# A change to a kernel

A Trainium2 kernel in raw Bass. Each change is traced through the code before it is run; then its result is given, and at the end why.

## The inputs

From the reference program:

~~~python
D_MODEL = 1024
BATCH = 1
SEQ = 512
DEPTH = 1
EPS = 1e-6
GLA_HEADS = 4
GLA_DK = 64
GLA_DV = 128
GLA_GATE_RANK = 16
GLA_TAU = 16.0
GLA_CHUNK = 64
DSA_HEADS = 8
DSA_Q_RANK = 256
DSA_KV_RANK = 128
DSA_HEAD_DIM = 64
DSA_V_DIM = 64
IDX_HEADS = 8
IDX_DIM = 32
DSA_TOPK_MAX = 256
Q_BLOCK = 128
MLSTM_HEADS = 4
MLSTM_DQK = 64
MLSTM_DV = 128
MLSTM_CONV = 4
MLSTM_CHUNK = 64
N_EXPERTS = 64
TOP_K = 6
N_GROUPS = 8
TOPK_GROUPS = 4
EXPERT_FF = 256
SHARED_FF = 256
ROUTED_SCALE = 2.5
TOKEN_BLOCK = 128
GLA_QK = GLA_HEADS * GLA_DK
GLA_V = GLA_HEADS * GLA_DV
DSA_V = DSA_HEADS * DSA_V_DIM
MLSTM_QK = MLSTM_HEADS * MLSTM_DQK
MLSTM_V = MLSTM_HEADS * MLSTM_DV
IN_SIZES = (GLA_QK, GLA_QK, GLA_V, GLA_V, GLA_GATE_RANK,
            DSA_Q_RANK, DSA_KV_RANK, IDX_DIM, IDX_HEADS,
            MLSTM_QK, MLSTM_QK, MLSTM_V, MLSTM_HEADS, MLSTM_HEADS, MLSTM_V,
            3 * D_MODEL)
N_IN = sum(IN_SIZES)
kernel_name = 'hybrid_gla_dsa_mlstm_moe'
~~~

The reference program's inputs, by name, type and shape:

~~~text
x: float32 [1, 512, 1024]
c: float32 [1, 1024]
ada_w: float32 [1, 1024, 6144]
ada_b: float32 [1, 6144]
norm_mix: float32 [1, 1024]
norm_ffn: float32 [1, 1024]
w_in: float32 [1, 1024, 6592]
gla_w_a2: float32 [1, 16, 256]
gla_b_a: float32 [1, 256]
gla_norm: float32 [1, 512]
dsa_norm_q: float32 [1, 256]
dsa_norm_kv: float32 [1, 128]
dsa_w_uq: float32 [1, 256, 8, 64]
dsa_w_uk: float32 [1, 128, 8, 64]
dsa_w_uv: float32 [1, 128, 8, 64]
dsa_w_qi: float32 [1, 256, 8, 32]
mlstm_conv: float32 [1, 4, 512]
mlstm_b_i: float32 [1, 4]
mlstm_b_f: float32 [1, 4]
mlstm_norm: float32 [1, 512]
w_up_a: float32 [1, 512, 1024]
w_up_b: float32 [1, 512, 1024]
w_up_c: float32 [1, 512, 1024]
w_o: float32 [1, 1024, 1024]
router_w: float32 [1, 1024, 64]
router_bias: float32 [1, 64]
exp_w_gate: float32 [1, 64, 1024, 256]
exp_w_up: float32 [1, 64, 1024, 256]
exp_w_down: float32 [1, 64, 256, 1024]
sh_w_gate: float32 [1, 1024, 256]
sh_w_up: float32 [1, 1024, 256]
sh_w_down: float32 [1, 256, 1024]
norm_final: float32 [1024]
~~~

## The kernel

This version passes the check below. Parts that the changes do not touch are left out, as marked.

~~~python
from contextlib import ExitStack
import numpy as np
import concourse.bass as bass
from concourse import mybir
F32 = mybir.dt.float32
F32R = mybir.dt.float32r
I32 = mybir.dt.int32
U32 = mybir.dt.uint32
ALU = mybir.AluOpType
ACT = mybir.ActivationFunctionType
AX = mybir.AxisListType.X
P = 128
BANKS = 8
# ... lines 14 to 112 left out
def hybrid_kernel(nc, a, out):
    T, D = a["x"].shape[1:]
    TT, KT = T // P, D // P
# ... lines 116 to 119 left out
    WIDE, NARROW = 128, 64
    COLS = 50
# ... lines 122 to 126 left out
    with ctx:
        sems = {}
        def sem(name):
            if name not in sems:
                sems[name] = ctx.enter_context(nc.semaphore(name))
            return sems[name]
        def sb(name, shape, dt=F32):
            return ctx.enter_context(nc.sbuf_tensor(name, shape, dt))
# ... lines 135 to 139 left out
        bank = [ctx.enter_context(nc.psum_tensor(f"bank{i}", [P, 512], F32)) for i in range(BANKS)]
# ... lines 141 to 151 left out
        before = sb("before", [P, P])
# ... lines 153 to 157 left out
        stat = sb("stat", [P, 16])
# ... lines 159 to 224 left out
        rb0 = Region(oT[1][:].rearrange("p a b -> p (a b)"), 0, 2048)
        craw, kidxT = rb0.take(3, T), rb0.take(T)
        Dm, ckr, w_uv = rb.take(TT, T), rb.take(TT, P), rb.take(T)
        distv = rb.take(896)
        rb1 = Region(arena, rb.at, END)
        qTb = rb1.take(4, T)
        sqB = arena[:, END - 3 * T:END].rearrange("p (k t) -> p k t", t=T)
        rsB = [sqB[:, 0, :], sqB[:, 2, :]]
        assert rc.at <= 20352 and END - 3 * T >= 20864
        w_uq, w_uk, ukT = rb1.take(2, T), rb1.take(T), rb1.take(4, P)
        w_qi = arena[:, 20352:20864].rearrange("p (k n) -> p k n", k=2)
        rl = [rb1.take(T) for _ in range(2)]
        I_s = rb1.take(T)
        selm = craw[:, 0, :].bitcast(I32)
        act_two = sb("act_two", [P, T])
        top8 = sb("top8", [P, 8])
        rb2 = Region(arena, rb.at, END)
        Pn, PT, olT = rb2.take(8, T), rb2.take(TT, T), rb2.take(8, T)
        L = [qiT[:, b, :] for b in range(2)]
        rbE = Region(arena, 19328, END)
        sgateE, upE, accE = rbE.take(2, T), rbE.take(2, T), rbE.take(2, T)
        nmax, psum = sb("nmax", [P, 8]), sb("psum", [P, 8])
        modB = arena[:, 18432:22528].rearrange("p (a b) -> p a b", a=4)
        mT = arena[:, 14336:18432].rearrange("p (a b) -> p a b", a=8)
        rm = Region(arena, 0, 14336)
        oT_hi = [arenap[:, 2048 * b:2048 * b + 2048].rearrange("p (a b) -> p a b", a=4) for b in range(3)]
        oT_lo = oTp
        rm.at = 6144
        nffn = rm.take(D)
        sgate = [rm.take(T) for _ in range(2)]
        mtmp = [rm.take(T) for _ in range(2)]
        cond_merge = [rm.take(T) for _ in range(2)]
        mT_hi = arenap[:, rm.at:rm.at + 4096].rearrange("p (a b) -> p a b", a=8)
        mT_lo = arenap[:, 14336:18432].rearrange("p (a b) -> p a b", a=8)
        wtmp = arena[:, 5632:6144]
        rm = Region(arena, 0, 6144)
        h2 = rm.take(TT, D)
        sqx = rm.take(D)
        re = Region(arena, 0, 14336)
        ringf = ring[:].rearrange("p s n -> p (s n)")
        rw_ = Region(ringf, 0, 12288)
        w_at = [None, None]
        for b in (1, 0):
            w_at[b] = rw_.at
            rw_.at += 6144
        def pieces(t, at):
            return [t[:, at + 2048 * k:at + 2048 * k + 2048] for k in range(3)]
# ... lines 272 to 278 stand in the diff
        rx = Region(arena, 14336, 18432)
        xg = [rx.take(D) for _ in range(2)]
        ys = [rx.take(D) for _ in range(2)]
        xe_hi, xe_lo = (t[:].rearrange("p a b -> p (a b)")[:, 0:D] for t in (oTp[0], oTp[2]))
        xe = oT[0][:].rearrange("p a b -> p (a b)")[:, D:D + 8 * NARROW].rearrange("p (j t) -> p j t", j=8)
        ro = Region(oT[1][:].rearrange("p a b -> p (a b)"), 0, 2048)
        sge = [ro.take(FF) for _ in range(2)]
        acte = [ro.take(FF) for _ in range(2)]
        rp = Region(oTp[1][:].rearrange("p a b -> p (a b)"), ro.at, 2048)
        ae = ro.take(2, NARROW)
        rp.at = ro.at
        ae_hi, ae_lo = rp.take(2, P, dt=F32R), rp.take(2, P, dt=F32R)
        rr = Region(oT[2][:].rearrange("p a b -> p (a b)"), 0, 2048)
        score, selr, mall = rr.take(TT, E), rr.take(TT, E), rr.take(TT, E)
        rk = Region(arena, 6144, 12288)
        onehot, picked = rk.take(TT, TOPK, E), rk.take(TT, TOPK, E)
        gtop = rk.take(TT * GROUPS, 8)
        gsc, gm8, gm4, gmask, em8, em6 = (rk.take(TT, 8) for _ in range(6))
        eidx, slotA = rk.take(TT, 8, dt=U32), rk.take(TT, E)
        wsum = rk.take(TT)
        nwide, nnarrow, base_w, base_n, col_n = (rr.take(E) for _ in range(5))
        ends = rr.take(2 * E)
        limits = [rr.take(2 * E) for _ in range(2)]
        nsteps, unit_counts, half_steps = rr.take(8), rr.take(2 * E), rr.take(E)
        rbias = sb("rbias", [P, E])
        wk = sb("wk", [P, TT, 8])
        slotf, sloti = rk.take(TT, TOPK), rk.take(3, TT, TOPK, dt=I32)
        placef = rk.take(2, TT, TOPK)
        assert rk.at <= 10240
        row1 = sb("row1", [P, TT, TOPK])
        LISTS = 2 * COLS
        toks, rows_y, absent = (sb(n, [P, LISTS], I32) for n in ("toks", "rows_y", "absent"))
        is_row = [arena[:, at:at + TOPK * P].rearrange("p (k r) -> p k r", k=TOPK) for at in (16384, 17152)]
        is_unit = [v.rearrange("p (k u) -> p k u", k=TOPK)
                   for v in (arena[:, 13312:13312 + TOPK * LISTS], arena[:, 10240:10240 + TOPK * LISTS])]
        ucolf = sb("ucolf", [P, 2])
        ucmp = sb("ucmp", [P, 2 * COLS])
        uexp = sb("uexp", [1, 2 * COLS], I32)
        npair = sb("npair", [1, 1], I32)
        tok_of = [sb(f"tok_of{b}", [P, 1], I32) for b in range(2)]
        row_of = [sb(f"row_of{b}", [P, 1], I32) for b in range(2)]
        eall = sb("eall", [P, TT, 8])
        sgS = [oT[1][:, 2 + m, :] for m in range(2)]
        actS = [small, act_two]
        yk = [[t[:, at + D * k:at + D * k + D] for k in range(TOPK)] for t, at in ((arena, 0), (arena, 6144), (ringf, 0))]
        yk += [[ringf[:, 10240 + D * k:10240 + D * k + D] for k in range(2)]
# ... lines 325 to 404 left out
        def done(eng, name):
            n = number[name]
            eng.wait_ge(sem("products_done"), n + 1)
            return bank[n % BANKS]
# ... lines 409 to 424 left out
        def _(sp):
# ... lines 426 to 428 left out
            for name, n in (("down_used", 1), ("y_read", 2)):
# ... lines 430 to 506 left out
            sp.dma_start(nfin, a["norm_final"].rearrange("(o d) -> o d", o=1).to_broadcast([P, D])).then_inc(sem("extra_loaded"), 16)
            sp.wait_ge(sem("table_ready"), 1)
            more = sp.value_load(npair[0:1, 0:1], min_val=1, max_val=COLS - 2)
# ... lines 510 to 529 left out
            with sp.Fori(0, more) as i:
# ... lines 531 to 535 left out
                sp.wait_ge(sem("down_used"), 2 * i + 1)
# ... lines 537 to 543 left out
            e = expert(1, more)
            sp.wait_ge(sem("down_used"), 2 * more + 1)
            load_piece(e, 1, 2)
            sp.wait_ge(sem("gu_used"), 4 * more + 1)
            sp.dma_start(w_shd, a["sh_w_down"][0].rearrange("(p m) n -> p m n", m=2)).then_inc(sem("extra_loaded"), 16)
            for b in range(2):
                sp.wait_ge(sem(f"y_stored{b}"), 16 * more + 32)
# ... lines 551 to 554 left out
            for i in range(TT):
                sp.wait_ge(sem("out_ready"), i + 1)
# ... lines 557 to 559 left out
        def _(pool):
            g = nc.gpsimd
            chain = [0]
            def link(ins):
                chain[0] += 1
                ins.then_inc(sem("pool_chain"), 1)
                pool.wait_ge(sem("pool_chain"), chain[0])
# ... lines 567 to 590 left out
            link(g.memset(stat[:], 0.0))
# ... lines 592 to 642 left out
            pool.wait_ge(sem("table_ready"), 1)
            more = pool.value_load(npair[0:1, 0:1], min_val=1, max_val=COLS - 2)
            def gather(b, rows=None):
                n = (WIDE, NARROW)[b]
                pool.sem_inc(sem("gathers_begun"), 1)
                g.indirect_dma_start(out=xg[b][0:n], out_offset=None, in_=h_dram[:, :],
                                     in_offset=bass.IndirectOffsetOnAxis(ap=rows[0:n] if rows is not None else tok_of[b][0:n, 0:1], axis=0),
                                     bounds_check=T - 1, oob_is_err=False).then_inc(sem(f"xg_loaded{b}"), 16)
            for b in range(2):
                n = (WIDE, NARROW)[b]
                g.indirect_dma_start(out=y_dram[:, :], out_offset=bass.IndirectOffsetOnAxis(ap=row_of[b][0:n, 0:1], axis=0),
                                     in_=xg[b][0:n], in_offset=None, bounds_check=T * TOPK - 1, oob_is_err=False
                                     ).then_inc(sem(f"y_stored{b}"), 16)
            def copy_list(dst, lists, u, n):
                g.tensor_copy(dst[:, :], lists[:, bass.ds(u, 1)]).then_inc(sem("list_copied"), 1)
                pool.wait_ge(sem("list_copied"), n)
            pool.wait_ge(sem("rows_stored"), 16 * TT)
            pool.wait_ge(sem("lists_ready"), 1)
            for b in range(2):
                gather(b, toks[:, COLS * b:COLS * b + 1])
            def scatter(b, i, stored, n):
                rows = (WIDE, NARROW)[b]
                pool.wait_ge(sem(f"y_stored{b}"), stored)
                copy_list(row_of[b], rows_y, i + COLS * b, n)
                pool.wait_ge(sem("y_read"), 4 * i + 2 * b + 4)
                pool.sem_inc(sem("gathers_begun"), 1)
                g.indirect_dma_start(out=y_dram[:, :], out_offset=bass.IndirectOffsetOnAxis(ap=row_of[b][0:rows, 0:1], axis=0),
                                     in_=ys[b][0:rows], in_offset=None, bounds_check=T * TOPK - 1, oob_is_err=False
                                     ).then_inc(sem(f"y_stored{b}"), 16)
            pool.wait_ge(sem("turned"), 2)
            copy_list(tok_of[0], toks, 1, 1)
            gather(0)
            pool.wait_ge(sem("turned"), 3)
            copy_list(tok_of[1], toks, COLS + 1, 2)
            gather(1)
            with pool.Fori(0, more) as i:
                pool.wait_ge(sem("turned"), 3 * i + 5)
                copy_list(tok_of[0], toks, i + 2, 4 * i + 3)
                gather(0)
                scatter(0, i, 16 * i + 16, 4 * i + 4)
                pool.wait_ge(sem("turned"), 3 * i + 6)
                copy_list(tok_of[1], toks, i + COLS + 2, 4 * i + 5)
                gather(1)
                scatter(1, i, 16 * i + 16, 4 * i + 6)
            for b in range(2):
                scatter(b, more, 16 * more + 16, 4 * more + 3 + b)
# ... lines 689 to 695 stand in the diff
        def _(pe):
            mm = nc.tensor.matmul
            nxt = [0]
            def begin(name):
                n = nxt[0]
                assert products[n][0] == name, (products[n][0], name)
                nxt[0] += 1
                if n >= BANKS:
                    _, s, v = products[n - BANKS]
                    pe.wait_ge(sem(s), v)
                return bank[n % BANKS]
            def end(ins):
                ins.then_inc(sem("products_done"), 1)
            def column_sums(name, c, sums):
                b = begin(name)
                pe.wait_ge(sem("cond_ready"), c + 1)
                for m in range(4):
                    ins = mm(b[:, m:m + 1], sums[:, tile_cols(m)], groups[:, 0:1], start=True, stop=True)
                end(ins)
            def condition(name, halves):
                b = begin(name)
                for h in range(2):
                    w = halves(h)
                    for q in range(4):
                        k = 4 * h + q
                        ins = mm(b[32 * q:32 * q + 32, :], cs[:, k:k + 1].to_broadcast([P, 32]), w[:, q, :],
                                 start=(h == 0), stop=(h == 1))
                end(ins)
            def further_condition(c):
                def halves(h):
                    loaded(pe, f"adr{c}{h}")
                    return ring_view(f"adr{c}{h}", 0, 4, 512)
                condition(f"pb{c}", halves)
            def turn_rows(j):
                b = begin(f"xT{j}")
                for i in range(TT):
                    ins = nc.tensor.transpose(b[:, tile_cols(i)], xn[:, i, tile_cols(j)], ident[:, :])
                end(ins)
            pe.wait_ge(sem("cs_ready"), 1)
            pe.wait_ge(sem("ada_loaded0"), 32)
            def first_condition(c):
                if c:
                    pe.wait_ge(sem(f"ada_loaded{c % 3}"), (32, 16, 16, 48)[c])
                condition(f"pa{c}", lambda h: adaw[c % 3][:, 4 * h:4 * h + 4, :])
            def first_sums(c):
                column_sums(f"mc{c}", c, cond0[c % 2])
# ... lines 742 to 1072 left out
            def reserve(name):
                n = number[name]
                pe.wait_ge(sem(products[n - BANKS][1]), products[n - BANKS][2])
                return bank[n % BANKS]
# ... lines 1077 to 1119 left out
                pe.wait_ge(sem(s), v)
            pe.wait_ge(sem("table_ready"), 1)
            more = pe.value_load(npair[0:1, 0:1], min_val=1, max_val=COLS - 2)
            def turn(half):
                rows = xg[0].rearrange("t (p j) -> t j p", j=8)
                for q in range(4):
                    ins = nc.tensor.transpose(bank[half][:, tile_cols(q)], rows[:, 4 * half + q, :], ident[:, :])
                ins.then_inc(sem("turned"), 1)
            def turn_narrow():
                rows = xg[1][0:NARROW].rearrange("t (p j) -> t j p", j=8)
                for j in range(8):
                    ins = nc.tensor.transpose(bank[7][:, NARROW * j:NARROW * j + NARROW], rows[:, j, :], ident[0:NARROW, 0:NARROW])
                ins.then_inc(sem("turned"), 1)
            def gate_up(i):
                out_gu = bank[2][:, :].rearrange("p (g f) -> p g f", g=2)
                for k in range(2):
                    hi, lo = (w[k].rearrange("p (g j f) -> p g j f", g=2, j=4) for w in (w_hi, w_lo))
                    pe.wait_ge(sem("xe_hi_ready"), 3 * i + k + 1)
                    pe.wait_ge(sem("xe_lo_ready"), 2 * i + k + 1)
                    pe.wait_ge(sem("gu_hi_ready"), 2 * i + k + 1)
                    for j in range(4):
                        for x_, t in enumerate((xe_hi, xe_lo)):
                            mm(out_gu, t[:, tile_cols(4 * k + j)], hi[:, :, j, :],
                               start=(k == 0 and j == 0 and x_ == 0), stop=False)
                    pe.wait_ge(sem("gu_lo_ready"), 2 * i + k + 1)
                    for j in range(4):
                        ins = mm(out_gu, xe_hi[:, tile_cols(4 * k + j)], lo[:, :, j, :], start=False,
                                 stop=(k == 1 and j == 3))
                    ins.then_inc(sem("gu_used"), 1)
            def gate_up_narrow(i):
                pe.wait_ge(sem("xe_hi_ready"), 3 * i + 3)
                for k in range(2):
                    w = w_raw[1][k].rearrange("p (g j f) -> p g j f", g=2, j=4)
                    pe.wait_ge(sem(f"w_loaded1{k}"), 32 * i + 32)
                    for j in range(4):
                        for h in range(2):
                            r_ = slice(NARROW * h, NARROW * h + NARROW)
                            ins = mm(bank[3][r_, 0:FF].rearrange("p (g f) -> p g f", g=2), xe[:, 4 * k + j, :],
                                     w[:, :, j, tile_cols(h)], start=(k == 0 and j == 0), stop=(k == 1 and j == 3))
                    ins.then_inc(sem("gu_used"), 1)
            def act_turn(i):
                pe.wait_ge(sem("acte_ready"), 2 * i + 1)
                rows = acte[0].rearrange("t (p m) -> t m p", m=2)
                for m in range(2):
                    ins = nc.tensor.transpose(bank[6][:, tile_cols(m)], rows[:, m, :], ident[:, :])
                ins.then_inc(sem("acte_turned"), 1)
# ... lines 1166 to 1182 stand in the diff
                pe.wait_ge(sem("down_hi_ready"), i + 1)
                pe.wait_ge(sem("down_lo_ready"), i + 1)
                pe.wait_ge(sem("y_read"), 4 * i + 2)
                for n in range(2):
                    terms = [(t[:, m, :], w[:, m, 512 * n:512 * n + 512]) for m in range(2)
                             for t, w in ((ae_hi, hi), (ae_lo, hi), (ae_hi, lo))]
# ... lines 1189 to 1194 stand in the diff
                turn(half)
            pe.wait_ge(sem("xg_loaded1"), 16)
            bank_free(2)
            gate_up(0)
            for n in range(3, BANKS):
                bank_free(n)
            turn_narrow()
            act_turn(0)
            with pe.Fori(0, more) as i:
                gate_up_narrow(i)
                pe.wait_ge(sem("xg_loaded0"), 16 * i + 32)
                turn(0)
                turn(1)
                down(i)
                act_turn_narrow(i)
                gate_up(i + 1)
                pe.wait_ge(sem("xg_loaded1"), 16 * i + 32)
                down_narrow(i)
# ... lines 1213 to 1221 stand in the diff
                        mm(bank[2 * i + n][:, :], actS[m][:, tile_cols(i)], w_shd[:, m, 512 * n:512 * n + 512],
                           start=(m == 0), stop=False)
            pe.wait_ge(sem("extra_loaded"), 144)
# ... lines 1225 to 1244 stand in the diff
            chain = [0]
            def link(ins):
                chain[0] += 1
                ins.then_inc(sem("act_chain"), 1)
                act.wait_ge(sem("act_chain"), chain[0])
            act.wait_ge(sem("ada_loaded0"), 32)
            A(cs[:, :], c_in[:, :], ACT.Silu).then_inc(sem("cs_ready"), 1)
            act.wait_ge(sem("cleared"), CONSTS_READY)
            def keep_condition(name, out):
                b = done(act, name)
                A(out, b[:, :], ACT.Copy).then_inc(sem("cond_ready"), 1)
            keep_condition("pa0", cond0[0])
            act.wait_ge(sem("x_loaded"), 16)
            for i in range(TT):
                link(A(junk, x[:, i, :], ACT.Square, accum_out=stat[:, i:i + 1]))
            A(stat[:, 4:8], stat[:, 0:4], ACT.Sqrt, scale=1.0 / D, bias=epsc[:, 0:1]).then_inc(sem("rms_ready"), 1)
            def split_hi(name):
                loaded(act, name)
                n = size_of(name)
                A(hi_view(name, 1, n), ring_view(name, 0, 1, n), ACT.Copy).then_inc(sem("hi_split"), 1)
            keep_condition("pa1", cond0[1])
            act.wait_ge(sem("rstd_ready"), 1)
            for i in range(2, TT):
                A(xn[:, i, :], x[:, i, :], ACT.Copy, scale=stat[:, 8 + i:9 + i]).then_inc(sem("xn_ready"), 1)
            done(act, "mc0")
            keep_condition("pa2", cond0[0])
            done(act, "mc1")
            keep_condition("pa3", cond0[1])
            act.wait_ge(sem("ada_loaded1"), 96)
            A(wsm_hi, wsm, ACT.Copy).then_inc(sem("few_hi_ready"), 1)
            act.wait_ge(sem("mod1_ready"), 1)
            for j in range(8):
                b = done(act, f"xT{j}")
                if j in ACT_SHIFTS:
                    if j >= 4:
                        act.wait_ge(sem("hT_lo_ready"), j - 3)
                    A(h32[j % 4], b[:, :], ACT.Identity, scale=mod1[:, j:j + 1], bias=mod1[:, 8 + j:9 + j]
                      ).then_inc(sem("h32_ready"), 1)
                A(hT_hi[:, j, :], b[:, :], ACT.Identity, scale=mod1[:, j:j + 1], bias=mod1[:, 8 + j:9 + j]
                  ).then_inc(sem("hT_ready"), 1)
                if j == 5:
                    split_hi("w_qa")
            split_hi("w_ka")
            split_hi("w_va0")
            b = done(act, "small")
            A(small[:, :], b[:, :], ACT.Copy).then_inc(sem("small_ready"), 1)
# ... lines 1291 to 1295 left out
            for f in range(2):
                b = done(act, f"qa{f}")
                A(qT[:, f, :], b[:, :], ACT.Copy, scale=0.125).then_inc(sem("qa_ready"), 1)
# ... lines 1299 to 1303 left out
            for f in range(2):
                b = done(act, f"kd{f}")
                A(kdr[:, :, f, :], b[:, :].rearrange("p (i k) -> p i k", i=TT), ACT.Copy).then_inc(sem("kdr_ready"), 1)
            def out_gate(m):
                b = done(act, f"ga{m}")
                A(sga[:, m, :], b[:, :], ACT.Copy).then_inc(sem("outgate_ready"), 1)
# ... lines 1310 to 1361 left out
            for h in range(4):
# ... lines 1363 to 1376 left out
                if h == 0:
                    split_hi("w_cl1")
                    act.wait_ge(sem("small_ready"), 1)
                    for q in range(4):
                        ins = A(kidxT[32 * q:32 * q + 32, :], small[32:64, :], ACT.Copy)
# ... lines 1382 to 1388 left out
                A(hC, b[:, :], ACT.Copy).then_inc(sem("hC_ready"), 1)
# ... lines 1390 to 1403 left out
            def early_copies(n):
                for r in range(2):
                    b = done(act, f"eu{n}{r}")
                    A(upE[:, r, :], b[:, :], ACT.Copy).then_inc(sem("eup_ready"), 1)
            early_sigmoids(0)
            for m in range(2):
                b = done(act, f"qi{m}")
                A(qiT[:, m, :], b[:, :], ACT.Copy, scale=float(32 ** -0.5)).then_inc(sem("qi_ready"), 1)
            for i in range(1, TT):
                for h in range(8):
                    if i == 2 and h == 0:
                        split_hi("wgE1")
                        b = done(act, "ckr")
                        A(ckr, b[:, :].rearrange("p (i k) -> p i k", i=TT), ACT.Copy).then_inc(sem("ckr_ready"), 1)
# ... lines 1418 to 1425 left out
                    if i == 3 and h == 2:
                        b = done(act, "uk")
                        A(ukT, b[:, :].rearrange("p (i h) -> p i h", i=4), ACT.Copy).then_inc(sem("ukT_ready"), 1)
# ... lines 1429 to 1433 left out
            for m in range(4):
                b = done(act, f"q{m}")
                A(qTb[:, m, :], b[:, :], ACT.Copy).then_inc(sem("q_ready"), 1)
            for h in range(8):
                b = done(act, f"ql{h}")
                A(qlT[:, h, :], b[:, :], ACT.Copy, scale=0.125).then_inc(sem("q_ready"), 1)
            early_sigmoids(3)
            early_copies(3)
            for n in range(-1, 8):
                for k in range(4):
# ... lines 1444 to 1452 left out
                    if n >= 0 and k <= i:
# ... lines 1454 to 1456 left out
                        A(PT[:, k, :], b[:, :], ACT.Copy).then_inc(sem("PT_ready"), 1)
# ... lines 1458 to 1462 left out
            for m in range(4):
                b = done(act, f"ob{m}")
                A(oT[1][:, m, :], b[:, :], ACT.Copy).then_inc(sem("oTB_ready"), 1)
            act.wait_ge(sem("oTB_ready"), 4)
            for br in SPLIT_ORDER:
                A(oT_hi[br], oT[br][:, :, :], ACT.Copy).then_inc(sem("oT_hi_ready"), 1)
            for n, (m, br) in enumerate(merge_steps()):
# ... lines 1470 to 1477 left out
                if br == 2 or m < 4:
                    for r in range(2):
                        act.wait_ge(sem("mT_ready"), m + r + 1)
                        A(mT_hi[:, m + r, :], mT[:, m + r, :], ACT.Copy).then_inc(sem("mT_hi_ready"), 1)
            split_hi("wo2")
            split_hi("wo3")
            def squares(i):
                act.wait_ge(sem("rows_ready"), i + 1)
                link(A(sqx, x[:, i, :], ACT.Square, accum_out=stat[:, 8 + i:9 + i]))
                A(stat[:, 12 + i:13 + i], stat[:, 8 + i:9 + i], ACT.Sqrt, scale=1.0 / D, bias=epsc[:, 0:1]).then_inc(sem("rms_ready"), 1)
            def turned_h2(i):
                for g in range(2):
                    b = done(act, f"hT2{i}{g}")
                    A(hT[:, 4 * g:4 * g + 4, tile_cols(i)], b[:, :].rearrange("p (j t) -> p j t", j=4), ACT.Copy
                      ).then_inc(sem("h2T_ready"), 1)
            def logits(i):
                b = done(act, f"rt{i}")
                A(score[:, i, :], b[:, 0:E], ACT.Sigmoid).then_inc(sem("rt_ready"), 1)
            squares(0)
            squares(1)
            squares(2)
            turned_h2(0)
            squares(3)
            turned_h2(1)
            turned_h2(2)
            turned_h2(3)
            for i in range(TT):
                logits(i)
            for m in range(2):
                b = done(act, f"sg{m}")
                A(sgS[m], b[:, :], ACT.Silu).then_inc(sem("sg_ready"), 1)
            act.wait_ge(sem("table_ready"), 1)
            more = act.value_load(npair[0:1, 0:1], min_val=1, max_val=COLS - 2)
            def gate_hi(i, k, used=None):
                act.wait_ge(sem(f"w_loaded0{k}"), 32 * i + 32)
                if used is not None:
                    act.wait_ge(sem("gu_used"), 4 * used + k + 1)
                A(w_hi[k], w_raw[0][k], ACT.Copy).then_inc(sem("gu_hi_ready"), 1)
            def down_hi(i, used=None):
                act.wait_ge(sem("w_loaded02"), 16 * i + 16)
                if used is not None:
                    act.wait_ge(sem("down_used"), 2 * used + 2)
                A(w_hi[2], w_raw[0][2], ACT.Copy).then_inc(sem("down_hi_ready"), 1)
            def turned(i):
                for half in range(2):
                    act.wait_ge(sem("turned"), 3 * i + half + 1)
                    A(xe_hi[:, 512 * half:512 * half + 512], bank[half][:, :], ACT.Copy).then_inc(sem("xe_hi_ready"), 1)
            def turned_narrow(i):
                act.wait_ge(sem("turned"), 3 * i + 3)
                A(xe, bank[7][:, :].rearrange("p (j t) -> p j t", j=8), ACT.Copy).then_inc(sem("xe_hi_ready"), 1)
            def gated(i, b):
                n = (FF, P)[b]
                act.wait_ge(sem("gu_used"), 4 * i + 2 * b + 2)
                A(sge[b][:, 0:n], bank[2 + b][:, 0:n], ACT.Silu).then_inc(sem("sge_ready"), 1)
            def act_turned(i, b):
                n = (FF, P)[b]
# ... lines 1534 to 1542 stand in the diff
                        act.wait_ge(sem("y_begun"), i + 1)
                    A(ys[0][:, 512 * n:512 * n + 512], bank[4 + n][:, :], ACT.Copy).then_inc(sem("y_read"), 1)
            def store_narrow(i, stored):
                act.wait_ge(sem("y_stored1"), stored)
                act.wait_ge(sem("down_used"), 2 * i + 3)
                for n in range(2):
                    A(ys[1][0:NARROW, 512 * n:512 * n + 512], bank[4][NARROW * n:NARROW * n + NARROW, :], ACT.Copy
                      ).then_inc(sem("y_read"), 1)
            for k in range(2):
                gate_hi(0, k)
            turned(0)
            act.wait_ge(sem("actS_ready"), 2)
            gated(0, 0)
            down_hi(0)
            turned_narrow(0)
            with act.Fori(0, more) as i:
                act_turned(i, 0)
                gated(i, 1)
                turned(i + 1)
                for k in range(2):
                    gate_hi(i + 1, k, i)
                store_y(i, 16 * i + 16)
                act_turned(i, 1)
                gated(i + 1, 0)
                down_hi(i + 1, i)
                turned_narrow(i + 1)
# ... lines 1569 to 1582 stand in the diff
        def _(dve):
            v = nc.vector
            chain = [0]
            def link(ins):
                chain[0] += 1
                ins.then_inc(sem("dve_chain"), 1)
                dve.wait_ge(sem("dve_chain"), chain[0])
            dve.wait_ge(sem("cleared"), CONSTS_READY)
            link(v.tensor_tensor(level_mask[:, 7, :], level_mask[:, 0, :], level_mask[:, 1, :], ALU.bitwise_xor))
            b = level_mask[:, 0, :]
            link(v.tensor_copy(b, before[:, :]))
            link(v.memset(level_mask[:, 6, :], 1000))
            link(v.copy_predicated(level_mask[:, 6, :], b, level_mask[:, 7, :]))
            for l in range(6):
                v.tensor_scalar(level_mask[:, l, :], level_mask[:, 6, :], float(P >> l), None, ALU.is_lt)
            link(v.tensor_scalar(level_mask[:, 7, :], level_mask[:, 7, :], 0.0, None, ALU.is_equal))
            link(v.tensor_scalar(level_mask[:, 6, :], level_mask[:, 6, :], 2.0, None, ALU.is_lt))
            dve.wait_ge(sem("rms_ready"), 1)
            v.reciprocal(stat[:, 8:12], stat[:, 4:8]).then_inc(sem("rstd_ready"), 1)
            dve.wait_ge(sem("rstd_ready"), 1)
            dve.wait_ge(sem("x_loaded"), 16)
            for i in range(2):
                v.tensor_scalar(xn[:, i, :], x[:, i, :], stat[:, 8 + i:9 + i], None, ALU.mult).then_inc(sem("xn_ready"), 1)
            b = done(dve, "params")
            v.tensor_copy(par[:, :], b[:, 0:53]).then_inc(sem("params_ready"), 1)
            dve.wait_ge(sem("params_ready"), 1)
            def further_columns(c):
                b = done(dve, f"mb{c}")
                v.tensor_copy(modcol[:, 4 * c:4 * c + 4], b[:, 0:4]).then_inc(sem("mb_ready"), 1)
            def split_lo(name):
                n = size_of(name)
                split_wait(dve, name, "hi_split")
                v.tensor_tensor(lo_view(name, 1, n), ring_view(name, 0, 1, n), hi_view(name, 1, n).bitcast(F32),
                                ALU.subtract).then_inc(sem("lo_split"), 1)
            for c in range(4):
                b = done(dve, f"mc{c}")
                d0 = (8, 12, 0, 4)[c]
                v.tensor_tensor(mod1[:, d0:d0 + 4], b[:, 0:4], par[:, 8 + 4 * c:12 + 4 * c], ALU.add
                                ).then_inc(sem("mc_ready"), 1)
            dve.wait_ge(sem("mc_ready"), 4)
            v.scalar_tensor_tensor(out=mod1[:, 0:8], in0=mod1[:, 0:8], scalar=1.0, in1=par[:, 0:8], op0=ALU.add,
                                   op1=ALU.mult).then_inc(sem("mod1_ready"), 1)
            dve.wait_ge(sem("mod1_ready"), 1)
            shift_at = {}
            def shifted(j):
                if j in ACT_SHIFTS:
# ... lines 1629 to 1699 left out
            def level_mul(l):
# ... lines 1701 to 1704 left out
                def halves(t):
                    return t.rearrange("p f t -> p (f t)").rearrange("p (n b) -> p n b", b=2 * h)
                v.tensor_tensor(halves(kE[l % 2])[:, :, 0:h], halves(kT)[:, :, 0:h], halves(decay)[:, :, 0:h], ALU.mult)
                v.tensor_tensor(halves(qE[l % 2])[:, :, h:2 * h], halves(qT)[:, :, h:2 * h],
                                halves(decay)[:, :, h:2 * h], ALU.mult).then_inc(sem("level_ready"), 1)
# ... lines 1710 to 1984 left out
            for k, (i, q) in enumerate(wo_order()):
# ... lines 1986 to 1998 left out
                link(v.reciprocal(stat[:, 12 + i:13 + i], stat[:, 12 + i:13 + i]))
                link(v.scalar_tensor_tensor(out=h2[:, i, :], in0=x[:, i, :], scalar=stat[:, 12 + i:13 + i],
# ... lines 2001 to 2046 left out
            link(v.tensor_scalar(counts, b[:, 0:E], float(NARROW), None, ALU.is_gt))
            for q in range(1, TT):
                link(v.scalar_tensor_tensor(out=counts, in0=b[:, 0:E], scalar=float(WIDE * q + NARROW), in1=counts,
# ... lines 2050 to 2137 left out
                                ).then_inc(sem("gu_lo_ready" if k < 2 else "down_lo_ready"), 1)
            link(v.tensor_reduce(wk[:, :, 0:TOPK], picked, AX, ALU.add))
            link(v.tensor_reduce(wsum, wk[:, :, 0:TOPK], AX, ALU.add))
            link(v.reciprocal(wsum, wsum))
            for i in range(TT):
                ins = v.tensor_scalar(wk[:, i, 0:TOPK], wk[:, i, 0:TOPK], wsum[:, i:i + 1], 2.5, ALU.mult, ALU.mult)
            link(ins)
            weights_lo(0, 0)
            dve.wait_ge(sem("table_ready"), 1)
            more = dve.value_load(npair[0:1, 0:1], min_val=1, max_val=COLS - 2)
            def turned(i):
                for half in range(2):
                    dve.wait_ge(sem("xe_hi_ready"), 3 * i + half + 1)
                    s_ = slice(512 * half, 512 * half + 512)
                    v.tensor_tensor(xe_lo[:, s_], bank[half][:, :], xe_hi[:, s_].bitcast(F32), ALU.subtract
                                    ).then_inc(sem("xe_lo_ready"), 1)
            def gated(i, b):
                n = (FF, P)[b]
                dve.wait_ge(sem("sge_ready"), 2 * i + b + 1)
                v.tensor_tensor(acte[b][:, 0:n], bank[2 + b][:, n:2 * n], sge[b][:, 0:n], ALU.mult
                                ).then_inc(sem("acte_ready"), 1)
            def act_turned(i):
                dve.wait_ge(sem("ae_hi_ready"), 2 * i + 1)
                v.tensor_tensor(ae_lo, bank[6][:, 0:FF].rearrange("p (m t) -> p m t", m=2), ae_hi.bitcast(F32),
                                ALU.subtract).then_inc(sem("ae_lo_ready"), 1)
            turned(0)
            weights_lo(0, 1)
            shared_act(1)
            gated(0, 0)
            weights_lo(0, 2)
            with dve.Fori(0, more) as i:
                act_turned(i)
                gated(i, 1)
                turned(i + 1)
                weights_lo(i + 1, 0)
                weights_lo(i + 1, 1)
                gated(i + 1, 0)
                weights_lo(i + 1, 2)
            act_turned(more)
            gated(more, 1)
            dve.wait_ge(sem("extra_loaded"), 128)
            def root_inverse(i):
                dve.wait_ge(sem("rms_ready"), i + 6)
                return v.reciprocal(stat[:, 4 + i:5 + i], stat[:, 4 + i:5 + i])
            dve.wait_ge(sem("gu_used"), 4 * more + 2)
            for i in range(TT):
# ... lines 2184 to 2189 stand in the diff
                link(v.tensor_scalar(r_, yk[i][k0], wk[:, i, k0:k0 + 1], None, ALU.mult))
# ... lines 2191 to 2199 stand in the diff
                    ins = v.tensor_tensor(r_[:, s_], r_[:, s_], bank[2 * i + h][:, :], ALU.add)
                link(ins)
                if last < TOPK:
                    dve.wait_ge(sem("yk_loaded35"), 16)
# ... lines 2204 to 2213 stand in the diff
        'exp_w_up', 'exp_w_down', 'sh_w_gate', 'sh_w_up', 'sh_w_down', 'norm_final']
def kernel(**inputs):
    import numpy as _np
    import concourse.bacc as _bacc
    from concourse import mybir as _mybir
    from concourse.bass_utils import run_bass_kernel_spmd as _run
    nc = _bacc.Bacc("TRN2", target_bir_lowering=False, num_devices=1)
    arrays, aps = {}, {}
    for name in _INS:
        v = _np.ascontiguousarray(inputs[name])
        arrays[f"in_{name}"] = v
        aps[name] = nc.dram_tensor(f"in_{name}", v.shape, _mybir.dt.from_np(v.dtype), kind="ExternalInput").ap()
    shape = inputs["x"].shape
    out = nc.dram_tensor("out_0", shape, _mybir.dt.float32, kind="ExternalOutput").ap()
    hybrid_kernel(nc, aps, out)
    r = _run(nc, [arrays], core_ids=[0])
    return r.results[0]["out_0"]
~~~

## The check

Each version is built for the chip and then run in the instruction-level simulator with its race detector on. The run must end, and the outputs must be finite and agree with the reference within bounds. A version can fail by a data race, a semaphore race, a deadlock, NaN or inf, wrong values, a read of memory that it has not written, or a refusal by the build. The simulator fills memory that was never written with NaN and refuses most reads of bytes that still belong to an earlier tile.

## Change 1, to the kernel above

~~~diff
--- before.py
+++ after.py
@@ -272,7 +272,8 @@
         w_raw = [pieces(ringf, w_at[b]) for b in range(2)]
         w_shd = w_raw[0][0].rearrange("p (m n) -> p m n", m=2)
         diag = w_raw[0][1].rearrange("p (i k t) -> p i k t", i=TT, t=P)
-        SUMMED = (3, 3, 3, 3)
+        LAST_NARROW = 7
+        SUMMED = (3, 3, 3, 2)
         w_hi, w_lo = pieces(arenap, 0), pieces(arenap, 6144)
         re.at = 12288
         nfin = re.take(D)
@@ -689,7 +690,7 @@
             pool.wait_ge(sem("xg_loaded1"), 16 * more + 32)
             pool.wait_ge(sem("xg_loaded0"), 16 * more + 32)
             pool.wait_ge(sem("extra_loaded"), 128)
-            for i in range(TT - 1):
+            for i in range(TT - 2):
                 pool.wait_ge(sem("xn_ready"), TT + i + 1)
                 g.tensor_tensor(x[:, i, :], x[:, i, :], nfin, ALU.mult).then_inc(sem("out_ready"), 1)
         @block.tensor
@@ -1166,17 +1167,18 @@
             def act_turn_narrow(i):
                 pe.wait_ge(sem("acte_ready"), 2 * i + 2)
                 nc.tensor.transpose(bank[6][:, 0:P], acte[1][:, 0:P], ident[:, :]).then_inc(sem("acte_turned"), 1)
-            def down_narrow(i):
+            def down_narrow(i, out=4):
                 w = w_raw[1][2].rearrange("p (m n) -> p m n", m=2)
                 pe.wait_ge(sem("ae_hi_ready"), 2 * i + 2)
                 pe.wait_ge(sem("w_loaded12"), 16 * i + 16)
-                pe.wait_ge(sem("y_read"), 4 * i + 4)
+                if out == 4:
+                    pe.wait_ge(sem("y_read"), 4 * i + 4)
                 for m in range(2):
                     for n in range(2):
-                        ins = mm(bank[4][NARROW * n:NARROW * n + NARROW, :], ae[:, m, :], w[:, m, 512 * n:512 * n + 512],
+                        ins = mm(bank[out][NARROW * n:NARROW * n + NARROW, :], ae[:, m, :], w[:, m, 512 * n:512 * n + 512],
                                  start=(m == 0), stop=(m == 1))
                 ins.then_inc(sem("down_used"), 1)
-            def down(i):
+            def down(i, turn_between=False):
                 hi, lo = (w[2].rearrange("p (m n) -> p m n", m=2) for w in (w_hi, w_lo))
                 pe.wait_ge(sem("ae_hi_ready"), 2 * i + 1)
                 pe.wait_ge(sem("ae_lo_ready"), i + 1)
@@ -1189,6 +1191,8 @@
                     for q, (s_, w) in enumerate(terms):
                         ins = mm(bank[4 + n][:, :], s_, w, start=(q == 0), stop=(q == 5))
                     ins.then_inc(sem("down_used" if n else "y_begun"), 1)
+                    if turn_between and n == 0:
+                        act_turn_narrow(i)
             pe.wait_ge(sem("xg_loaded0"), 16)
             for half in range(2):
                 bank_free(half)
@@ -1213,9 +1217,8 @@
                 turn_narrow()
                 act_turn(i + 1)
             gate_up_narrow(more)
-            down(more)
-            act_turn_narrow(more)
-            down_narrow(more)
+            down(more, turn_between=True)
+            down_narrow(more, LAST_NARROW)
             def shared_down(i):
                 for n in range(2):
                     for m in range(2):
@@ -1225,20 +1228,20 @@
             def sum_rows(i):
                 pe.wait_ge(sem("wkdiag_ready"), sum(SUMMED[:i + 1]))
                 pe.wait_ge(sem(f"yk_loaded{i}0"), 16)
-                if i == 3:
-                    pe.wait_ge(sem("yk_loaded32"), 16)
                 for n in range(2):
                     for k in range(SUMMED[i]):
                         ins = mm(bank[2 * i + n][:, :], diag[:, i, k, :], yk[i][k][:, 512 * n:512 * n + 512],
                                  start=False, stop=(k == SUMMED[i] - 1))
                 ins.then_inc(sem("sum_ready"), 1)
-            for i in (0, 1, 3):
-                shared_down(i)
+            shared_down(0)
+            shared_down(1)
             sum_rows(0)
             pe.wait_ge(sem("y_read"), 4 * more + 6)
             shared_down(2)
-            for i in (1, 2, 3):
-                sum_rows(i)
+            sum_rows(1)
+            shared_down(3)
+            sum_rows(2)
+            sum_rows(3)
         @block.scalar
         def _(act):
             A = nc.scalar.activation
@@ -1534,9 +1537,9 @@
                 act.wait_ge(sem("acte_turned"), 2 * i + b + 1)
                 A(ae if b else ae_hi, bank[6][:, 0:n].rearrange("p (m t) -> p m t", m=2), ACT.Copy
                   ).then_inc(sem("ae_hi_ready"), 1)
-            def store_y(i, stored):
+            def store_y(i, stored, halves=(0, 1)):
                 act.wait_ge(sem("y_stored0"), stored)
-                for n in range(2):
+                for n in halves:
                     if n:
                         act.wait_ge(sem("down_used"), 2 * i + 2)
                     else:
@@ -1569,14 +1572,17 @@
                 store_narrow(i, 16 * i + 16)
             act_turned(more, 0)
             gated(more, 1)
-            store_y(more, 16 * more + 16)
+            store_y(more, 16 * more + 16, halves=(0,))
             act_turned(more, 1)
-            store_narrow(more, 16 * more + 16)
+            store_y(more, 16 * more + 16, halves=(1,))
+            act.wait_ge(sem("y_stored1"), 16 * more + 16)
+            act.wait_ge(sem("down_used"), 2 * more + 3)
+            A(ys[1][0:NARROW, 0:512], bank[LAST_NARROW][0:NARROW, :], ACT.Copy).then_inc(sem("y_read"), 1)
             for i in range(TT):
                 act.wait_ge(sem("rows_ready"), TT + i + 1)
                 link(A(sq_out, x[:, i, :], ACT.Square, accum_out=stat[:, i:i + 1]))
                 A(stat[:, 4 + i:5 + i], stat[:, i:i + 1], ACT.Sqrt, scale=1.0 / D, bias=epsc[:, 0:1]).then_inc(sem("rms_ready"), 1)
-                if i < TT - 1:
+                if i < TT - 2:
                     act.wait_ge(sem("rstd_ready"), i + 2)
                     A(x[:, i, :], x[:, i, :], ACT.Copy, scale=stat[:, 4 + i:5 + i]).then_inc(sem("xn_ready"), 1)
         @block.vector
@@ -2184,6 +2190,10 @@
                 for k in range(SUMMED[i]):
                     v.tensor_scalar(diag[:, i, k, :], ident[:, :], wk[:, i, k:k + 1], None, ALU.mult
                                     ).then_inc(sem("wkdiag_ready"), 1)
+            dve.wait_ge(sem("y_stored1"), 16 * more + 16)
+            dve.wait_ge(sem("down_used"), 2 * more + 3)
+            dve.wait_ge(sem("y_read"), 4 * more + 4)
+            v.tensor_copy(ys[1][0:NARROW, 512:1024], bank[LAST_NARROW][NARROW:2 * NARROW, :]).then_inc(sem("y_read"), 1)
             for i in range(TT):
                 r_, k0, last = routed[i % 2], SUMMED[i], TOPK - (i == TT - 1)
                 dve.wait_ge(sem(f"yk_loaded{i}{k0}"), 16)
@@ -2191,9 +2201,14 @@
                 def add_row(k):
                     return v.scalar_tensor_tensor(out=r_, in0=yk[i][k], scalar=wk[:, i, k:k + 1], in1=r_, op0=ALU.mult, op1=ALU.add)
                 for k in range(k0 + 1, last):
+                    if i == TT - 1 and k == 3:
+                        dve.wait_ge(sem("yk_loaded33"), 16)
                     link(add_row(k))
                     if i and k == k0 + 1:
-                        root_inverse(i - 1).then_inc(sem("rstd_ready"), 1)
+                        if i < TT - 1:
+                            root_inverse(i - 1).then_inc(sem("rstd_ready"), 1)
+                        else:
+                            link(root_inverse(i - 1))
                 dve.wait_ge(sem("sum_ready"), i + 1)
                 for h in range(2):
                     s_ = slice(512 * h, 512 * h + 512)
@@ -2204,10 +2219,13 @@
                     link(add_row(TOPK - 1))
                 link(v.tensor_tensor(r_, r_, modB[:, 3, :], ALU.mult))
                 v.tensor_tensor(x[:, i, :], x[:, i, :], r_, ALU.add).then_inc(sem("rows_ready"), 1)
+            def normed(i):
+                dve.wait_ge(sem("out_ready"), i)
+                v.scalar_tensor_tensor(out=x[:, i, :], in0=x[:, i, :], scalar=stat[:, 4 + i:5 + i], in1=nfin,
+                                       op0=ALU.mult, op1=ALU.mult).then_inc(sem("out_ready"), 1)
+            normed(TT - 2)
             link(root_inverse(TT - 1))
-            dve.wait_ge(sem("out_ready"), TT - 1)
-            v.scalar_tensor_tensor(out=x[:, TT - 1, :], in0=x[:, TT - 1, :], scalar=stat[:, 3 + TT:4 + TT], in1=nfin,
-                                   op0=ALU.mult, op1=ALU.mult).then_inc(sem("out_ready"), 1)
+            normed(TT - 1)
 _INS = ['x', 'c', 'ada_w', 'ada_b', 'norm_mix', 'norm_ffn', 'w_in', 'gla_w_a2', 'gla_b_a', 'gla_norm',
         'dsa_norm_q', 'dsa_norm_kv', 'dsa_w_uq', 'dsa_w_uk', 'dsa_w_uv', 'dsa_w_qi', 'mlstm_conv', 'mlstm_b_i',
         'mlstm_b_f', 'mlstm_norm', 'w_up_a', 'w_up_b', 'w_up_c', 'w_o', 'router_w', 'router_bias', 'exp_w_gate',
~~~

### Trace

1. The hunks, in order.
- `SUMMED` becomes (3,3,3,2), and `LAST_NARROW = 7` is new.
- Pool's final multiply covers i = 0, 1 only (`xn_ready`, `out_ready`).
- `down_narrow` gains `out`; for bank 7 it skips the `y_read` wait. `down` gains `turn_between`, which puts `act_turn_narrow` (bank 6) between banks 4 and 5.
- The PE tail is `down(more, turn_between=True)`, then `down_narrow(more, 7)`. The `yk_loaded32` wait goes, and `shared_down(3)` (banks 6, 7) moves after the `y_read` wait.
- `store_y` takes `halves`. The Act tail splits it around `act_turned(more, 1)` and copies only the low half of bank 7. The Act final scale covers i = 0, 1.
- DVE copies partitions 64–127 of bank 7 into `ys[1][0:64, 512:1024]`. It gains a `yk_loaded33` wait, keeps `root_inverse(2)` to itself, and runs `normed(2)` and `normed(3)`.

2. Base values. SP's `(("down_used", 1), ("y_read", 2))` fits the later counts if it pre-increments them. `scatter(0, i)` waits `y_read` 4i+4 and `scatter(1, i)` 4i+6. With two increments per store, `y_read` is 4i+2 before `store_y(i)`, 4i+4 after it and 4i+6 after the narrow one. `down_used` is 2i+2 after `down(i)` and 2i+3 after `down_narrow(i)`. At `more` = 1 the tail starts with `y_read` = 6 and `down_used` = 3.

3. `act_turn_narrow` inside `down`. Could bank 6 still be in use? `act_turn(more)` wrote it; Act's `act_turned(more, 0)` and DVE's `act_turned(more)` read it. `down` has already waited `ae_hi_ready` 2·more+1 and `ae_lo_ready` more+1, so both reads are complete. The transpose waits `acte_ready` 2·more+2, which comes from DVE `gated(more, 1)`. That needs `sge_ready` from Act `gated(more, 1)`, which stands before Act's first half store and depends on `gate_up_narrow(more)`, already issued. There is no cycle. Bank 4's group is closed (q == 5 stops) before the transpose, and bank 5's has not begun.

4. Act's order against PE. Act: half 0 waits `y_begun` more+1, incremented before the transpose; `y_read` becomes 4·more+3. Then `act_turned(more, 1)` waits `acte_turned` 2·more+2, given by the transpose, and writes `ae`. Does that overwrite something `down`'s second half reads? `down` reads `ae_hi` and `ae_lo`, taken after `rp.at = ro.at`, past `ae`; if `oTp[1]` aliases `oT[1]` they are still disjoint. The older readers of `ae`, `down_narrow(more-1)`, precede the transpose on PE, and the Trainium skill states that matmuls complete in program order. Half 1 then waits `down_used` 2·more+2, and `y_read` becomes 4·more+4.

5. `down_narrow(more, 7)` without the `y_read` wait. Is bank 7 free? Its last writer was `turn_narrow()`, in the last loop trip for unit `more`. Its only printed reader is Act `turned_narrow(more)`, which increments `xe_hi_ready` to 3·more+3. `gate_up_narrow(more)` waits `3 * i + 3` before its matmuls, ahead on the same queue, so the bank is free. The removed wait guarded bank 4, which is not written here. The two outputs at partitions 0 and 64 are different quadrants, and each begins with `start=(m == 0)`, so neither clears the other's bits. `ae` is guarded by `ae_hi_ready` 2·more+2.

6. The two copies out of bank 7. Act waits `y_stored1` 16·more+16 and `down_used` 2·more+3; DVE waits the same two. Partitions 0–63 go to Act and 64–127 to DVE: is that a collision when simultaneous? The Trainium skill, on PSUM, gives collisions by bank and 32-partition quadrant, with different quadrants of one bank measured clean; quadrants 0, 1 and 2, 3 are disjoint. The destinations are disjoint columns of `ys[1]`. A DVE read of PSUM in fp32 written to SBUF is legal, and `xg`/`ys` width D = 1024 holds 512:1024.

7. The copies' increments of `y_read` now come from two engines. Can an early DVE increment satisfy somebody's 4·more+4? DVE first waits `y_read` 4·more+4, so both of Act's `store_y` increments are already in. After that Act's and DVE's increments are unordered, but no printed wait sits at 4·more+5; the next is 4·more+6 (`scatter(1, more)` and PE), which needs both. `scatter(1, more)` therefore reads a complete `ys[1]`. It raises `y_stored1` past 16·more+16 only after both waits on that value have passed.

8. Does the DVE copy come too late, making a cycle? `yk` loads need `y_stored1` 16·more+32, hence `scatter(1, more)`, hence DVE's copy. Before the copy DVE needs `extra_loaded` 128, `gu_used` 4·more+2 and the `diag` scalings, none tied to `yk`. SP's w_shd load on `extra_loaded` is printed ahead of the `y_stored` waits, and PE's 144 for `w_shd` counts one load more than 128. PE reaches `down_narrow` before any `sum_rows`. `sum_rows(0)` stands before PE's `y_read` wait, but by then nothing that produces `y_read` remains on PE. No cycle appears.

9. Banks of the shared part. `shared_down(0)` uses banks 0, 1, whose readers were waited by `gate_up(more)`. `shared_down(1)` uses 2, 3, whose readers were covered by `acte_ready` 2·more+1 and 2·more+2. After `y_read` 4·more+6, `shared_down(2)` takes 4, 5 and `shared_down(3)` takes 6, 7; Act and DVE have finished bank 7, and `ae_hi_ready` 2·more+2 covered bank 6. Each `shared_down(i)` precedes `sum_rows(i)`: 0, 1, (0), 2, (1), 3, (2), (3). `sum_ready` rises in order of i.

10. Sums. `wkdiag_ready` thresholds are 3, 6, 9, 11, and DVE makes 3+3+3+2 = 11 increments. Row 3 now sums k = 0, 1 on PE and k = 2, 3, 4 and 5 on DVE, so all six terms are there. Which semaphores cover row 3? The passing code waited 30 and 32 for k = 0..2, 33 before k = 3 and 35 before k = 5. The first two buffers come from the `range(2)` list, so 30 fits k = 0, 1 and 32 fits k = 2. DVE now waits `yk_loaded32` through k0 = 2, `yk_loaded33` before k = 3, and 35 as before. SP's load lines are left out, so their exact form rests on these names.

11. The norm tail. Act raises `rms_ready` to 6..9. DVE at i = 1 and 2 runs `root_inverse(0)` and `(1)` with `rstd_ready` to 2 and 3, which serve Act's waits i+2 for i = 0, 1. At i = 3, k == 3 == k0+1, so `root_inverse(2)` is linked; it waits `rms_ready` 8, which follows Act's Square of x[2] and the `rows_ready` for it. Act needs nothing further from DVE for i = 2, so there is no stall.

12. `normed(2)` waits `out_ready` 2, both from Pool after `xn_ready` 5 and 6. It reads stat[:, 6], completed by the link, and x[2], whose write was observed through `rms_ready` 8. It raises `out_ready` to 3. `link(root_inverse(3))` waits `rms_ready` 9, after Act read x[3]. `normed(3)` waits `out_ready` 3, its own earlier increment, and uses stat[:, 7]. SP's waits 1..4 thus meet rows in order, and neither Act nor Pool touches x[2] after the Square.

13. Weighing. No step left a fault. The riskiest access is DVE's read of half of bank 7 together with its share of `y_read`. It is closed by `dve.wait_ge(sem("y_read"), 4 * more + 4)`, by the quadrant split, and by PE's 4·more+6 wait before `shared_down(3)`. What remains uncertain is the unseen load list for row 3 and the unseen `extra_loaded` order. The forecast is a pass.

Verdict before the run: it passes the check (chance of passing: 86 in 100).

### Result

The version passed the check. It also gave the right result on a Trainium2 chip.

## Why change 1 passed

A near version failed with a semaphore race:

~~~text
SemaphoreRace: DVE (I-7328) increments semaphore 158:y_read from 125 to 126 and is not ordered after Pool (I-702)'s wait for it >= 124, which can be met by Activation (I-5511) (incremented it to 124) and also by this update: on hardware the wait may pass after either.
~~~

From that version to this one:

~~~diff
--- before.py
+++ after.py
@@ -2193,4 +2193,5 @@
             dve.wait_ge(sem("y_stored1"), 16 * more + 16)
             dve.wait_ge(sem("down_used"), 2 * more + 3)
+            dve.wait_ge(sem("y_read"), 4 * more + 4)
             v.tensor_copy(ys[1][0:NARROW, 512:1024], bank[LAST_NARROW][NARROW:2 * NARROW, :]).then_inc(sem("y_read"), 1)
             for i in range(TT):
~~~

The easiest place to break was the change of the copies' `y_read` increments from one engine to two. With `more` = 30, as the message's numbers imply, Pool's `scatter(0, more)` waits 4·30+4 = 124, meant as "both halves of `ys[0]` copied by Activation". `scatter(1, more)` waits 126.

The near version's DVE copy waited only `y_stored1` and `down_used` 2·more+3. `down_narrow` needs `ae_hi_ready` 2·more+2, which Activation gives between its half copies, so only 123 was assured. The DVE increment could have been the 124th, releasing the scatter of `ys[0]` before its second half was written. That is the message: Pool's wait for at least 124 "can be met by Activation … and also by this update".

`dve.wait_ge(sem("y_read"), 4 * more + 4)` lets DVE increment only once Activation has brought the count to 124, so that threshold has one source. Activation's narrow copy and DVE's then make 125 and 126 in either order; no printed wait sits at 125, and 126 needs both. The rule that the message points to: a wait meant for one engine's increments must not be satisfiable by another engine's unordered increment in place of one of them.

The two reads of bank 7 take partitions 0–63 and 64–127, different quadrants, which the Trainium skill's PSUM page measured clean.

The trace in hindsight. The forecast was right. Step 7 decided it: it asked whether an early DVE increment could meet a 4·more+4 wait and closed that with the very line the near version lacks. Step 6 closed the shared bank by quadrant. Steps 8 and 10 rested on left-out SP load lines, for the `extra_loaded` order and for row 3's `yk` loads; step 2 inferred the SP pre-increments. The pass settles the load order and row 3's coverage as far as the simulator goes, and the chip run gave the right result. The message's 124 and 126 match the trace's 4·more+4 and 4·more+6 at `more` = 30.

To carry over. When a change gives a counted semaphore a second incrementing engine, check each existing threshold for whether the new increment could reach it first, and look for a wait that holds the new engine until the last single-source threshold is met.
